# A change to a kernel

A Trainium2 kernel in raw Bass. Each change is traced through the code before it is run; then its result is given, and at the end why.

## The inputs

From the reference program:

~~~python
D_MODEL = 1024
BATCH = 1
SEQ = 256
DEPTH = 2
DH = 64
QBLK = 128
NSA_HEADS = 8
NSA_GROUPS = 2
NSA_R = NSA_HEADS // NSA_GROUPS
L_CMP = 32
D_CMP = 16
CMP_HIDDEN = 128
L_SLC = 64
N_SEL = 8
WINDOW = 512
MLA_HEADS = 4
MLA_NOPE = 64
MLA_ROPE = 32
MLA_V = 64
MLA_Q_LORA = 384
MLA_KV_LORA = 128
ROPE_THETA = 10000.0
FOX_HEADS = 4
XA_HEADS = 4
MEM_LEN = 256
D_FF = 4 * D_MODEL
T5_BUCKETS = 32
T5_MAX_DIST = 128
NSA_W = NSA_HEADS * DH
NSA_KV = NSA_GROUPS * DH
MLA_W = MLA_HEADS * MLA_V
FOX_W = FOX_HEADS * DH
XA_W = XA_HEADS * DH
IN_SIZES = (NSA_W, NSA_KV, NSA_KV, NSA_KV, NSA_KV, NSA_KV, NSA_KV, 3 * NSA_HEADS,
            MLA_Q_LORA, MLA_KV_LORA, MLA_ROPE,
            FOX_W, FOX_W, FOX_W, FOX_HEADS)
N_IN = sum(IN_SIZES)
DN_ALPHA = (2 * DEPTH) ** 0.25
DN_BETA = (8 * DEPTH) ** -0.25
LN_EPS = 1e-5
RMS_EPS = 1e-6
NEG = -1e30
FORCE = 1e4
BRANCH_W = D_MODEL // 2
N_BRANCHES = 3
POOL_WINDOWS = (2, 4, 8, 16)
POOL_GROUPS = 4
RET_HEADS = 4
RET_CHUNK = 128
def setup_inputs(seed=0):
    out = dict(first_inputs(seed))
    for name, value in second_inputs(seed + 1).items():
        if name != "x":
            out[name + "_2"] = value
    return out
def setup_inputs(seed=0):
    import zlib
    import numpy as np
    out = dict(_drawn_inputs(seed))
    spreads = {}
    factors = {'cmp_pe': 6.588,
     'mla_q_norm': 8.0,
     'mla_kv_norm': 8.0,
     'b_ada_2': 4.66,
     'pool_scale_2': 3.999,
     'ret_norm_g_2': 6.827,
     'rwkv_w2_2': 7.319,
     'rwkv_a0_2': 7.826,
     'rwkv_k_k_2': 3.738,
     'rwkv_k_a_2': 3.877,
     'rwkv_ln_w_2': 7.105,
     'rwkv_ln_b_2': 43.423}
    for name, (base, spread) in spreads.items():
        noise = np.random.default_rng([zlib.crc32(name.encode()), seed]).standard_normal(out[name].shape)
        drawn = base * np.exp(spread * noise) if base else spread * noise
        out[name] = __import__('jax').numpy.asarray(drawn.astype(out[name].dtype))
    for name, factor in factors.items():
        out[name] = (out[name] * factor).astype(out[name].dtype)
    return out
~~~

## The kernel

This version passes the check below. Parts that the changes do not touch are left out, as marked.

~~~python
import collections
from contextlib import ExitStack
import numpy as np
import concourse.bass as bass
from concourse import mybir
F32 = mybir.dt.float32
I32 = mybir.dt.int32
F32R = mybir.dt.float32r
ALU = mybir.AluOpType
ACT = mybir.ActivationFunctionType
AX = mybir.AxisListType.X
L = 2
# ... lines 13 to 18 left out
    table, at = {}, 0
# ... lines 20 to 31 left out
C2O, C2N = offsets(C2)
# ... lines 33 to 52 left out
NARROW = {"misc": 512, "rw6": 1024}
FIRST = """misc fq fk fv cq0 cq1 nq0 nq1 kskw vsvw cmpk cmpv g0_0 g0_1 g0_2 g0_3 g1_0 g1_1 g1_2
# ... lines 55 to 57 left out
SECOND = """rw6 rw0 rw1 rw2 rw3 rw4 rw5 rq0 rq1 rk0 rk1 u0 u1 rv0 rv1 rg0 rg1 pg0 pg1
         wg0 wg1 h0_0 h0_1 h0_2 h0_3 h1_0 h1_1 h1_2 h1_3 h2_0 h2_1 h2_2 h2_3 bw0_0 bw0_1 bw1_0 bw1_1
         bw2_0 bw2_1 out0 out1 out2 out3"""
LATER = FIRST.replace("misc fq", "fq misc")
PLAN = [(l, key, NARROW.get(key, PW)) for parts in ((FIRST, LATER), (SECOND, SECOND)) for l in range(L)
        for key in parts[l].split()]
PIECE = {(l, key): n for n, (l, key, width) in enumerate(PLAN)}
WINDOWED = FIRST.split()
POOL_LOW = set(WINDOWED[WINDOWED.index("cq1"):WINDOWED.index("mix2")])
def low_on_pool(n):
# ... lines 68 to 74 stand in the diff
    if key in ("misc", "fq", "fk", "fv", "xq", "xo") or key[0:2] in ("rw", "rq", "rk", "rv", "rg", "pg", "wg") \
            or key in ("u0", "u1"):
        return n + 1
    if key in LAST_PAIR:
        return PIECE[l, LAST_PAIR[key]]
# ... lines 80 to 88 left out
    def now(self):
        return self.sem, self.n
    def mark(self, *name):
        self.table[name if len(name) > 1 else name[0]] = (self.sem, self.n)
# ... lines 93 to 102 left out
    def wait_ge(self, sem, n):
        if self.met.get(id(sem), 0) < n:
            self.met[id(sem)] = n
            self.e.wait_ge(sem, n)
# ... lines 107 to 124 left out
    def take(self, w, *name, keep=False):
        b = self.order.pop(0)
        if not keep:
            self.order.append(b)
        return self.hold(w, b, name)
# ... lines 130 to 147 left out
    def free(self, name, at):
        self.freed.setdefault(name, {})[id(at[0])] = at
def v(ap, **k):
    names = list(k)
    return ap.rearrange("p (" + " ".join(names) + ") -> p " + " ".join(names), **{a: b for a, b in k.items() if b})
def f32(a):
    return a.bitcast(F32)
class Mem:
    def __init__(self, nc, ctx):
        def sb(stack, name, cols):
            return stack.enter_context(nc.sbuf_tensor(name, [128, cols], F32))[:, :]
# ... lines 159 to 164 left out
        self.X = pair(ctx, "X", k=8, n=256)
        self.cg = cg = sb(ctx, "cg", CGN)
        G = lambda n: cg[:, CGO[n][0]:CGO[n][1]]
# ... lines 168 to 171 left out
        self.x3 = v(x, t=2, c=1024)
        self.small = sb(ctx, "small", 160)
# ... lines 174 to 178 left out
        self.cst = v(sb(ctx, "cst", 36 * L), l=L, c=36)
        s1 = ExitStack()
        S = lambda n, c: sb(s1, n, c)
# ... lines 182 to 189 left out
        self.bias = v(S("bias", 2048), h=8, k=256)
        self.rows = rows = S("rows", 2048)
        xh = S("xh", 2048)
        self.xh3 = v(xh, t=2, c=1024)
# ... lines 194 to 244 left out
        S = lambda n, c: sb(s2, n, c)
        self.c2 = c2 = S("c2", C2O["dm"][0])
# ... lines 247 to 250 left out
        self.grow = S("grow", 1024)
        self.mt = S("mt", 1024)
# ... lines 253 to 257 left out
        self.bt = v(S("bt_", 1024), c=4, n=256)
        self.kt = v(S("kt_", 1024), c=4, n=256)
# ... lines 260 to 265 left out
        self.sc2 = S("sc2", 160)
# ... lines 267 to 271 left out
        self.dm = v(late[:, 0:1536], h=4, n=384)
        self.pm0 = v(late[:, 1536:2560], g=4, n=256)
        self.pm1 = v(late[:, 2560:3072], g=4, n=128)
        self.fgr = self.AR.rearrange("p c n a k -> p (c n a k)")[:, 0:1024]
# ... lines 276 to 283 left out
        self.Z = [Zone(Z) for Z in zs]
# ... lines 285 to 288 left out
        self.xs = v(z(10, 4), t=2, c=1024)
        self.turn = [z(n, 1) for n in range(14, 18)]
# ... lines 291 to 337 left out
def jobs2():
    names = [f"{n}{j}" for n in ("rq", "rk", "u", "rv", "rg", "pg", "wg") for j in range(2)]
    first = [[n] for n in names]
# ... lines 341 to 363 left out
class Engines:
    def __init__(self, nc, ctx, A, out):
        sem = lambda n: ctx.enter_context(nc.semaphore(n))
        self.A, self.out = A, out
        self.mem = Mem(nc, ctx)
        self.psum = Psum(ctx.enter_context(nc.psum_tensor("ps", [128, 8, 512], F32)))
# ... lines 370 to 375 left out
        self.at = collections.defaultdict(lambda: (None, 0))
        self.done = collections.defaultdict(lambda: (None, 0))
# ... lines 378 to 382 left out
        self.here = {n: Arrival(s, self.at) for n, s in self.sems.items() if n not in
                     ("tensor", "vector", "scalar", "gpsimd")}
    def raw(self, n):
# ... lines 386 to 388 left out
def tensor_program(w, K):
    e, M, P, ps, at, done = w.e, K.mem, K.tensor, K.psum, K.at, K.done
    ident, ui, X = M.ident, M.ui, M.X
# ... lines 392 to 397 left out
    def turn(o, a):
        return e.transpose(o, a, ident[0:a.shape[0], 0:a.shape[0]])
# ... lines 400 to 403 left out
    def gemmT(l, name, key, xT, x_at, widths=(128, 128), nk=8, k0=0, ncol=256, col0=0, frees=True):
# ... lines 405 to 431 left out
    def gemmN(l, name, key, xT, x_at, ncol=256):
# ... lines 433 to 443 left out
    def wide(l, name, key, j, xT, x_at, first=True, last=True, tiles=(0, 1)):
        kh, ch = j // 2, j % 2
# ... lines 446 to 460 left out
    def wide_all(l, name, keys, xT, x_at, first=True, last=True):
# ... lines 462 to 467 left out
    def turn_x(src, name, *x_at):
        for i in range(2):
            for c in range(0, 8, 2):
                t = ps[(*name, c // 2)] if i else ps.take(w, *name, c // 2, keep=True)
                w.wait_ge(*at[x_at[c // 4][i]])
                for m in range(2):
                    last = turn(t[:, (m * 2 + i) * 128:(m * 2 + i + 1) * 128], src[:, i, (c + m) * 128:(c + m + 1) * 128])
                if i:
                    last.then_inc(*P(*name, c // 2))
                    ps.give(*name, c // 2)
# ... lines 478 to 509 left out
        nt, S = key_tiles(u), M.Sr[slot(l, u)]
# ... lines 511 to 726 left out
        for ch in range(2):
# ... lines 728 to 776 left out
    def job2(l, name):
        if name[0] == "h":
            gemm_half(l, name[0:4], name[0:4], int(name[5]), X, ("X", "h", l))
        elif name == "pr":
            P.mark("X read", l)
        elif name[0:2] == "bw":
            bq, hf, m = int(name[2]), int(name[4]), int(name[6])
            gemmT(l, ("bw", bq, 2 * hf + m), name[0:5], X, ("PR", l), nk=4, k0=4 * bq, ncol=512, col0=256 * m, frees=m == 1)
        elif name[0:2] in ("rg", "pg", "wg"):
            gemmT(l, name, name, X, ("X", "h", l))
        else:
            gemmN(l, name, name, X, ("X", "h", l))
    def retention_scores(l, h):
        Z = M.Z[l]
        t = ps.take(w, "ST", h, l)
        for i in range(2):
            w.wait_ge(*at["qT", i, l])
            w.wait_ge(*at["kT", i, l])
        mm(t[:, 0:256], Z.kTr[:, h, 0:128], Z.qTr[:, h, :], True, True)
# ... lines 796 to 802 stand in the diff
        jobs.fill()
        w2a2 = M.v2b[:, 512:1024]
        w.wait_ge(*at["v2b", l])
# ... lines 806 to 819 left out
        for c in range(4):
            last = mm(t[0:8, 0:256], M.hsel[:, c, :], M.kt[:, c, :], c == 0, c == 3)
# ... lines 822 to 945 left out
        Z = M.Z[l]
# ... lines 947 to 953 left out
        Z = M.Z[l]
# ... lines 955 to 1053 left out
def vector_program(w, K):
    e, M, V, ps, at, done = w.e, K.mem, K.vector, K.psum, K.at, K.done
    X, x3, xh3, small, ui = M.X, M.x3, M.xh3, M.small, M.ui
# ... lines 1057 to 1059 left out
    def split_to(n, half=1):
        while state["split"] <= min(2 * n + half, 2 * len(PLAN) - 1):
            m, h = divmod(state["split"], 2)
            state["split"] += 1
            if not low_on_pool(m):
                raw, (hi, lo), c = K.raw(m), K.part(m), PLAN[m][2] // 2
                w.wait_ge(*at["hi", m, h])
                e.tensor_tensor(lo[:, h * c:h * c + c], raw[:, h * c:h * c + c], f32(hi[:, h * c:h * c + c]),
                                ALU.subtract).then_inc(*V("low", m, h))
    def use(l, key):
        split_to(ahead(PIECE[l, key]))
    def use_half(l, name):
        key, m = name.split(".")
        split_to(PIECE[l, key] + 1 + int(m))
    def bank(*name):
        w.wait_ge(*done[name if len(name) > 1 else name[0]])
        return ps[name]
    def low(raw, hl, *name):
        return e.tensor_tensor(hl[1], raw, f32(hl[0]), ALU.subtract).then_inc(*V(*name))
# ... lines 1079 to 1081 left out
    def residual(l, name, i, ch):
        o, t = x3[:, i, ch * 512:(ch + 1) * 512], bank(name, i, ch, l)
        e.scalar_tensor_tensor(out=o, in0=o, scalar=ALPHA, in1=t[:, :], op0=ALU.mult, op1=ALU.add).then_inc(*V())
        ps.free((name, i, ch, l), V.now())
        w.wait_ge(*V.now())
        stats(i, ch)
    def stats(i, ch):
        q = 64 + 24 * i + 6 * ch
        e.bn_stats(small[:, q:q + 6], x3[:, i, ch * 512:(ch + 1) * 512]).then_inc(*V())
    def variance(l, n, i):
        s, name = small, f"ln{n}"
        w.wait_ge(*V.now())
        e.bn_aggr(s[:, 24 + 2 * i:26 + 2 * i], s[:, 64 + 24 * i:76 + 24 * i]).then_inc(*V())
        w.wait_ge(*V.now())
        e.tensor_scalar(s[:, 28 + i:29 + i], s[:, 25 + 2 * i:26 + 2 * i], 1e-5, None, ALU.add).then_inc(*V("var", name, i, l))
# ... lines 1097 to 1109 left out
    def add_and_norm(l, name, n, following):
        for i in range(2):
            for ch in range(2):
                residual(l, name, i, ch)
                if i and ch == 0:
                    normalize(l, n, 0)
                    split_to(following, 0)
            variance(l, n, i)
        normalize(l, n, 1)
        split_to(following)
# ... lines 1120 to 1126 left out
    def turned(src, dst, g, b, raws):
        for c in range(0, 8, 2):
            raw = v(raws[c // 2], c=2, n=256)
            if c % 4 == 0:
                t = bank(*src, c // 2)
                for m in range(2):
                    e.tensor_scalar(raw[:, m, :], t[:, m * 256:(m + 1) * 256], g[:, c + m:c + m + 1],
                                    b[:, c + m:c + m + 1], ALU.mult, ALU.add).then_inc(*V("Xraw", *dst, c // 2))
                ps.free((*src, c // 2), V.now())
        for c in range(0, 8, 2):
            raw = v(raws[c // 2], c=2, n=256)
            w.wait_ge(*at[("Xhi",) + dst + (c // 2,)])
            low(raw, [h[:, c:c + 2, :] for h in X], *dst, c // 2)
# ... lines 1140 to 1169 left out
    def soften(l, u):
# ... lines 1171 to 1179 left out
        S = M.Sr[slot(l, u)][:, :, 0:nk]
        scale = float(96 ** -0.5) if u[0] == "m" else 0.125
# ... lines 1182 to 1185 left out
        e.tensor_reduce(column(M.nmv, u), S, AX, ALU.max, negate=True).then_inc(*V("max", u, l))
# ... lines 1187 to 1257 left out
    def cmp_hidden(l, s_):
        t = bank(f"h{s_}", l)
        ga, gb, bias = M.hs[:, 320:350], M.hs[:, 352:382], M.hs[:, 350:351]
# ... lines 1261 to 1305 left out
                e.tensor_copy(M.bias[:, 2 * i:2 * i + 2, :], bank("bias", i)[:, :]).then_inc(*V("bias", i))
# ... lines 1307 to 1381 left out
        e.tensor_tensor(v(M.xtmp, h=8, d=64), v(t[:, :], h=8, d=64), ri.unsqueeze(2).to_broadcast([128, 8, 64]),
                        ALU.mult).then_inc(*V())
# ... lines 1384 to 1407 left out
    def mixer(l):
# ... lines 1409 to 1429 left out
        for bq in (2, 1, 0):
            for j in range(4):
# ... lines 1432 to 1442 left out
                else:
                    tmp = M.Pr[k % 2]
# ... lines 1445 to 1484 left out
        for ch in range(2):
# ... lines 1486 to 1496 left out
    def angles():
        small_, cs, tmp = small, M.cs, M.Pr[0]
# ... lines 1499 to 1525 left out
    def small_constants(l):
# ... lines 1527 to 1536 left out
        e.tensor_scalar(c[:, 32:36], second_vectors(l, "ka"), -1.0, 1.0, ALU.mult, ALU.add).then_inc(*V("cst", l))
# ... lines 1538 to 1544 left out
    def modulation(l, t):
        o = M.ada[t % ADA_SLOTS]
        w.wait_ge(*at["ada", l, t])
        e.scalar_tensor_tensor(out=o, in0=o, scalar=0.5, in1=M.crow, op0=ALU.mult, op1=ALU.mult,
                               accum_out=M.adac[:, 24 * l + t:24 * l + t + 1]).then_inc(*V("ada sum", l, t))
    def mlp(l):
        for g in range(4):
            for j in range(4 * g, 4 * g + 4):
                use(l, f"up{j}")
                raw = M.raws[j % 2]
                hv = v(raw, c=2, n=256)
# ... lines 1556 to 1558 left out
                low(hv, [h[:, 2 * (j % 4):2 * (j % 4) + 2, :] for h in M.A1], "h", l, g, j % 4)
# ... lines 1560 to 1563 left out
            for j in range(4):
                use(l, f"dn{j}_{g}")
                if g < 3:
                    modulation(l, 8 * g + 4 + j)
                elif j == 0:
                    small_constants(l)
# ... lines 1570 to 1587 stand in the diff
    for l in range(L):
        mixer(l)
        cross(l)
        mlp(l)
    V.mark("v", "first block")
    sc2 = M.sc2
    def begins(what, l):
# ... lines 1595 to 1615 stand in the diff
        elif name == "pr":
            for n, src, k in (("P", M.sgP, 0), ("R", M.sgR, 4)):
                w.wait_ge(*at["PRhi", n, l])
                e.tensor_tensor(X[1][:, k:k + 4, :], src, f32(X[0][:, k:k + 4, :]), ALU.subtract).then_inc(
# ... lines 1620 to 1624 left out
        elif name[0:2] in ("rg", "pg", "wg"):
            use(l, name)
# ... lines 1627 to 1649 left out
    def headnorm(banks, name, n, d, eps, dsts):
        nh = n * len(banks)
        st, mv = sc2[:, 48:48 + 6 * nh], sc2[:, 100:100 + 2 * nh]
# ... lines 1653 to 1659 left out
        for h in range(nh):
            e.bn_aggr(mv[:, 2 * h:2 * h + 2], st[:, 6 * h:6 * h + 6]).then_inc(*V())
        w.wait_ge(*V.now())
        e.tensor_scalar(va, mv2[:, :, 1], eps, None, ALU.add).then_inc(*V("hvar", *name))
        for b, dst in zip(banks, dsts):
            k = n * banks.index(b)
            e.tensor_tensor(dst, v(ps[b][:, 0:n * d], h=n, d=d), mv2[:, k:k + n, 0].unsqueeze(2).to_broadcast([128, n, d]),
                            ALU.subtract).then_inc(*V())
# ... lines 1668 to 1672 left out
                last.then_inc(*V())
            last = e.tensor_tensor(dst, dst, rv[:, k * n:k * n + n].unsqueeze(2).to_broadcast([128, n, d]), ALU.mult)
        return last
# ... lines 1676 to 1691 stand in the diff
        prev = 0
        for j in (6, 0, 1, 2, 3, 4, 5):
            nch = 2 if j < 6 else 1
            use(l, f"rw{j}")
            dst = (M.r4, M.k4, M.v4)[j // 2][:, 2 * (j % 2):2 * (j % 2) + 2, :] if j < 6 else Z.wa.unsqueeze(1)
            w.wait_ge(*at["praw", j, l])
            e.tensor_tensor(dst, Z.praw[:, 0:nch, 0:256], Z.praw[:, 0:nch, 1:257], ALU.subtract).then_inc(*V())
# ... lines 1699 to 1706 left out
        lw, cu, aa, r4, k4, v4, ee, bt, kt = M.lw, M.cu, M.aa, M.r4, M.k4, M.v4, Z.ee, M.bt, M.kt
        e.tensor_scalar(lw, lw, -0.5 * EH, -0.5 * EH, ALU.mult, ALU.add).then_inc(*V())
        w.wait_ge(*V.now())
        for c in range(4):
            for i in range(2):
                n_ = slice(i * 128, (i + 1) * 128)
                e.tensor_tensor_scan(cu[:, c, n_], ui[:, 128:256], lw[:, c, n_], 0.0, ALU.mult, ALU.add).then_inc(*V())
# ... lines 1714 to 1717 left out
        e.tensor_tensor(sS, cu8[:, :, 0, 127], cu8[:, :, 0, 63], ALU.subtract).then_inc(*V())
# ... lines 1719 to 1723 left out
        e.tensor_tensor(cu_f, cu_f, mid.unsqueeze(2).to_broadcast([128, 8, 128]), ALU.subtract).then_inc(*V("cm", l))
# ... lines 1725 to 1820 left out
    def turn_y(l, i):
        n_ = slice(i * 128, (i + 1) * 128)
# ... lines 1823 to 1830 left out
    def rwkv_low(l, i):
        n_ = slice(i * 128, (i + 1) * 128)
# ... lines 1833 to 1839 left out
    def chunk(l, i, jobs):
        Z = M.Z[l]
# ... lines 1842 to 1902 left out
        if i == 0:
            w.wait_ge(*at["sS", l])
            for q in range(2):
                t = bank("S1", q, l)
                e.tensor_tensor(M.S1[:, 2 * q:2 * q + 2, :], v(t[:, 0:128], c=2, d=64),
                                sc2[:, 36 + 2 * q:38 + 2 * q].unsqueeze(2).to_broadcast([128, 2, 64]), ALU.mult).then_inc(*V("S1", l))
                ps.free(("S1", q, l), V.now())
        w.wait_ge(*done["chunk", i, l])
# ... lines 1911 to 1919 stand in the diff
        for i in range(2):
            chunk(l, i, jobs)
        turn_y(l, 1)
# ... lines 1923 to 1925 left out
        V.mark("A2", l, 1)
        jobs.rest()
        for j in range(4):
# ... lines 1929 to 1955 stand in the diff
    state = {"split": 0}
    def act(o, a, f, **k):
        return e.activation(o, a, f, **k)
    def copy(o, a):
        return e.activation(o, a, ACT.Copy)
    def split_to(n):
        while state["split"] <= min(n, len(PLAN) - 1):
            m = state["split"]
            state["split"] += 1
            raw, hi, c = K.raw(m), K.part(m)[0], PLAN[m][2] // 2
            w.wait_ge(*at["piece", m])
            if m >= SPLIT:
                w.wait_ge(*done["piece", m - SPLIT])
            for h in range(2):
                copy(hi[:, h * c:h * c + c], raw[:, h * c:h * c + c]).then_inc(*S("hi", m, h))
    def use(l, key):
        split_to(ahead(PIECE[l, key]))
    def use_half(l, name):
        key, m = name.split(".")
        split_to(PIECE[l, key] + 1 + int(m))
    def bank(*name):
        w.wait_ge(*done[name if len(name) > 1 else name[0]])
        return ps[name]
    def copy_out(l, name, dst, src):
        copy(dst, src).then_inc(*S(name, l))
        ps.free((name, l), S.now())
    def layernorm(l, n):
        name = f"ln{n}"
        if n == 0:
            w.wait_ge(*done["OT", 3, l])
        else:
            w.wait_ge(*done["T", f"ln{n - 1}", l, 3])
            w.wait_ge(*at["x", f"ln{n - 1}", l])
        for i, h in ((0, 0), (0, 1), (1, 1)):
            c = slice(512 * h, 512 * h + 512)
            w.wait_ge(*at["shift", name, i, l])
            act(xh3[:, i, c], x3[:, i, c], ACT.Identity, scale=small[:, 30 + i:31 + i], bias=small[:, i:i + 1]).then_inc(
                *S("xh", i, h, name, l))
    def turned(src, dst, g, b, raws):
        def take(c):
            t = bank(*src, c // 2)
            raw = v(raws[c // 2], c=2, n=256)
            for m in range(2):
                act(raw[:, m, :], t[:, m * 256:(m + 1) * 256], ACT.Identity, scale=g[:, c + m:c + m + 1],
                    bias=b[:, c + m:c + m + 1]).then_inc(*S())
            ps.free((*src, c // 2), S.now())
        def high(c):
            if c % 4:
                w.wait_ge(*S.now())
            else:
                w.wait_ge(*at[("Xraw",) + dst + (c // 2,)])
            copy(X[0][:, c:c + 2, :], v(raws[c // 2], c=2, n=256)).then_inc(*S(*(("Xhi",) + dst + (c // 2,))))
        take(2)
        high(0)
        high(2)
        take(6)
        high(4)
        high(6)
# ... lines 2014 to 2055 left out
        act(az, az, ACT.Exp, scale=-1.0).then_inc(*S())
        w.wait_ge(*at["cg"])
        w.wait_ge(*S.now())
        act(az, az, ACT.Ln, bias=M.one).then_inc(*S("softplus", l))
        w.wait_ge(*at["misc", l])
        act(M.gt, M.misc[:, :, 32:56], ACT.Tanh, scale=0.5).then_inc(*S("tanh gt", l))
    def mla_norm(l):
# ... lines 2063 to 2065 left out
        for i in range(2):
            for m, (a, b, n) in enumerate(spans):
                act(M.xtmp[:, a:b], M.cq[:, i, a:b], ACT.Square, scale=float(n ** -0.5),
                    accum_out=small[:, 32 + 2 * i + m:33 + 2 * i + m]).then_inc(*S("sumsq", l))
# ... lines 2070 to 2152 left out
    def cross(l):
# ... lines 2154 to 2158 left out
        act(M.xq, v(bank("xq", l)[:, :], c=2, n=256), ACT.Copy, scale=0.125).then_inc(*S("xq", l))
# ... lines 2160 to 2171 left out
    def turned_cross(l, i):
        copy(M.A1[0][:, 0:2, i * 128:(i + 1) * 128], v(bank("xOT", i, l)[:, 0:256], c=2, n=128)).then_inc(*S("xOThi", i, l))
    def mlp(l):
        for g in range(4):
            for j in range(4 * g, 4 * g + 4):
                use(l, f"up{j}")
# ... lines 2178 to 2182 left out
                if j == 0:
                    w.wait_ge(*at["c", l])
                    for h in range(2):
                        act(M.Sr[h].rearrange("p j k -> p (j k)"), M.crow[:, 512 * h:512 * h + 512], ACT.Tanh,
                            scale=0.5).then_inc(*S("tanh c", l))
                ps.free((("up", j), l), S.now())
                w.wait_ge(*at["square", j, l])
                copy(M.A1[0][:, 2 * (j % 4):2 * (j % 4) + 2, :], hv).then_inc(*S("hhi", j, l))
            for j in range(4):
                use(l, f"dn{j}_{g}")
                if (l, g, j) == (0, 1, 0):
                    w.wait_ge(*at["angles"])
# ... lines 2195 to 2210 stand in the diff
    for l in range(L):
        mixer(l)
        cross(l)
        mlp(l)
    S.mark("s", "first block")
    def begins(what, l):
        w.wait_ge(*done[what, l])
        for q in "vg":
            w.wait_ge(*at[q, what, l])
    def job2(l, name):
        if name[0] == "h":
            use_half(l, name)
            if name[5] == "1":
                b, j, key = int(name[1]), int(name[3]), name[0:4]
                t = bank(key, l)
                begins("ph3", l)
                act(M.gates2[:, b, 2 * j:2 * j + 2, :], v(t[:, :], c=2, n=256), ACT.Tanh, scale=0.5).then_inc(*S("gates2", l))
                ps.free((key, l), S.now())
        elif name == "pr":
            w.wait_ge(*done["X read", l])
            w.wait_ge(*at["oP", l])
            copy(X[0][:, 0:4, :], M.sgP).then_inc(*S("PRhi", "P", l))
            w.wait_ge(*at["oR", l])
            copy(X[0][:, 4:8, :], M.sgR).then_inc(*S("PRhi", "R", l))
        elif name[0:2] == "bw":
            use_half(l, name)
        elif name[0:2] in ("rg", "pg", "wg"):
            use(l, name)
# ... lines 2239 to 2241 left out
            act(o, v(t[:, :], c=2, n=256), ACT.Tanh, scale=0.5).then_inc(*S("silu", name, l))
        else:
            use(l, name)
            Z, j = M.Z[l], int(name[-1])
            dst = {"rq": Z.rq3, "rk": Z.rk3, "u": Z.u3, "rv": Z.rv3}[name[:-1]]
            copy_out(l, name, dst[:, :, j * 256:(j + 1) * 256], v(bank(name, l)[:, :], t=2, c=256))
# ... lines 2248 to 2262 stand in the diff
            use(l, f"rw{j}")
            t = bank(("rw", j), l)
            w.wait_ge(*at[mixed])
            copy(Z.praw[:, 0:nch, 1:257], v(t[:, :], c=2, n=256)[:, 0:nch, :]).then_inc(*S("praw", j, l))
# ... lines 2267 to 2271 left out
        for cp in range(2):
            for n, dst, hb in (("lw", M.lw, c_[:, 24:28]), ("aa", M.aa, c_[:, 28:32])):
                t = bank(n, cp, l)
                for m in range(2):
                    c = 2 * cp + m
                    act(dst[:, c, :], t[:, m * 256:(m + 1) * 256], ACT.Tanh, scale=0.5, bias=hb[:, c:c + 1]).then_inc(
# ... lines 2278 to 2288 left out
        act(M.kt, M.bt, ACT.Square).then_inc(*S("kk2", l))
        jobs.fill()
        w.wait_ge(*at["n8 in", l])
        act(Z.n8, Z.n8, ACT.Sqrt).then_inc(*S("n8 root", l))
# ... lines 2293 to 2297 left out
        act(ee, M.cu, ACT.Exp, scale=-1.0).then_inc(*S("e-", l))
# ... lines 2299 to 2317 left out
        for hf in range(2):
            copy(M.grow[:, hf * 512:(hf + 1) * 512], bank("grow", hf, l)[:, :]).then_inc(*S("grow", l))
# ... lines 2320 to 2325 left out
    def rwkv_high(l, i):
        n_ = slice(i * 128, (i + 1) * 128)
        w.wait_ge(*at["oW", i, l])
        copy(M.A2[l][0][:, :, n_], M.sgW[:, :, n_]).then_inc(*S("A2hi", i, l))
    for l in range(L):
# ... lines 2331 to 2333 left out
        for i in range(2):
            for n in range(SLOTS):
                jobs.fill()
                if (i, n) == (0, 3):
                    w.wait_ge(*at["gated", l])
                    for c in range(4):
                        act(M.sgW[:, c, :], M.sgW[:, c, :], ACT.Copy, scale=M.v2[:, lnw + c:lnw + c + 1]).then_inc(*S("scaled", l))
# ... lines 2341 to 2345 left out
        for hf in range(2):
            use(l, f"bw2_{hf}")
            for j in (2 * hf, 2 * hf + 1):
                w.wait_ge(*at["merged2", 2, j, l])
                w.wait_ge(*done["PR read", l])
# ... lines 2351 to 2356 stand in the diff
    state = {"split": 0}
    def split_to(n):
        while state["split"] <= min(n, len(PLAN) - 1):
            m = state["split"]
            state["split"] += 1
            if low_on_pool(m):
                raw, (hi, lo), c = K.raw(m), K.part(m), PLAN[m][2] // 2
                for h in range(2):
                    w.wait_ge(*at["hi", m, h])
                    for a in range(h * c, h * c + c, 512):
                        o = slice(a, min(a + 512, h * c + c))
                        e.tensor_tensor(lo[:, o], raw[:, o], f32(hi[:, o]), ALU.subtract).then_inc(*G("low", m, h))
    def use(l, key):
        split_to(ahead(PIECE[l, key]))
    def use_half(l, name):
        key, m = name.split(".")
        split_to(PIECE[l, key] + 1 + int(m))
    def root(o, a, n):
        return e.tensor_tensor(o, a, M.negh.to_broadcast([128, n]), ALU.pow)
    def load_rows(l, n):
        e.dma_start(M.rows.rearrange("p (a c) -> p a c", a=2), A["lnrow"][l, n].partition_broadcast(128)).then_inc(
            *here["rows"]("rows", n, l))
    def job1(l, name):
        key = PROJ_T.get(name) or PROJ_N.get(name) or name
        if "." in name:
            use_half(l, name)
        elif (l, key) in PIECE:
            use(l, key)
    def layernorm(l, n):
        for i in range(2):
            w.wait_ge(*at["var", f"ln{n}", i, l])
            root(small[:, 30 + i:31 + i], small[:, 28 + i:29 + i], 1).then_inc(*G("rstd", f"ln{n}", i, l))
    def norm_rows(l, n):
        w.wait_ge(*((at["low", PIECE[l, "xo"], 1], at["ada sum", l, ADA - 1])[n] if n < 2 else at["low", PIECE[l + 1, "fv"], 1]))
        w.wait_ge(*at["rows", n, l])
# ... lines 2392 to 2402 left out
    def mixer(l):
# ... lines 2404 to 2416 left out
        if l == 0:
            w.wait_ge(*at["table"])
            e.dma_start(K.scr, M.hid[0:8, 1024:1536]).then_inc(*here["scr"]("scr"))
# ... lines 2420 to 2422 left out
            e.dma_start(M.toep, src).then_inc(*here["toep"]("toep"))
# ... lines 2424 to 2427 left out
        root(small[:, 36:40], small[:, 36:40], 4).then_inc(*G("crstd", l))
# ... lines 2429 to 2431 left out
        for b in (3, 2, 0, 1):
            use(l, f"br{b}")
        w.wait_ge(*at["merged", l])
        load_rows(l, 0)
        for j in range(4):
            use(l, f"mix{j}")
    e.dma_start(M.v1, A["v1"]).then_inc(*here["v1"]("v1"))
    w.wait_ge(*at["cg"])
    for l in range(L):
        mixer(l)
        layernorm(l, 0)
# ... lines 2443 to 2456 stand in the diff
        for q in "vs":
            w.wait_ge(*at[q, what, l])
    def rotate(l):
        Z = M.Z[l]
        a, b = (v(M.grow[:, 512 * k:512 * k + 512], h=4, s=2, d=64) for k in range(2))
        w.wait_ge(*at["cs"])
        for src, n in ((Z.rq3, "rq"), (Z.rk3, "rk")):
            w.wait_ge(*at[n + "0", l])
            w.wait_ge(*at[n + "1", l])
            for i in range(2):
# ... lines 2467 to 2474 left out
                e.tensor_tensor(s4[:, :, 0, :], a[:, :, 0, :], b[:, :, 1, :], ALU.subtract).then_inc(*G())
                e.tensor_tensor(s4[:, :, 1, :], b[:, :, 0, :], a[:, :, 1, :], ALU.add).then_inc(*G("rot", l))
    def job2(l, name):
        if "." in name:
            use_half(l, name)
        elif name != "pr":
            use(l, name)
        if name == "rk1":
            rotate(l)
# ... lines 2484 to 2501 stand in the diff
        w.wait_ge(*at["tanh aa", 1, l])
        e.tensor_scalar(M.aa, M.aa, 0.5, 0.5, ALU.mult, ALU.add).then_inc(*G("aa", l))
        for _ in range(5):
            jobs.fill()
        w.wait_ge(*at["bt a", l])
        c_, ka = M.cst[:, l, 32:36], V2N * l + V2O["ka"][0]
        for c in range(4):
            e.tensor_scalar(M.aa[:, c, :], M.aa[:, c, :], M.v2[:, ka + c:ka + c + 1], c_[:, c:c + 1], ALU.mult,
# ... lines 2510 to 2517 left out
        w.wait_ge(*done["turned", l])
        e.memset(Z.gb_flat, 0.0).then_inc(*G())
        unit = M.unit.unsqueeze(1).to_broadcast([128, 8, 64])
        w.wait_ge(*at["c2"])
# ... lines 2522 to 2524 left out
        w.wait_ge(*done["scored", l])
# ... lines 2526 to 2533 left out
        begins("ph3", l)
# ... lines 2535 to 2538 left out
            headnorm(8, "y", i, l)
            jobs.fill()
        G.mark("g", "end2", l)
# ... lines 2542 to 2551 stand in the diff
    def load_to(n):
        while state["piece"] <= min(n, len(PLAN) - 1):
            m = state["piece"]
            state["piece"] += 1
            if m >= RAW:
                w.wait_ge(*at["low", m - RAW, 1])
            l, key, width = PLAN[m]
            e.dma_start(K.raw(m), A["w"][PK[l, key], :, 0:width]).then_inc(*here[f"piece{m % RAW}"]("piece", m))
    def load(name, dst, src, *step):
        e.dma_start(dst, src).then_inc(*here[name](*(step or (name,))))
    def load_ada(l, t):
        load(f"ada{t % ADA_SLOTS}", M.ada[t % ADA_SLOTS], A["ada"][l, t], "ada", l, t)
    load("xT0", M.xTr[:, 0:4, :], A["xT"][:, 0:4, :])
    load_to(0)
    load("xT1", M.xTr[:, 4:8, :], A["xT"][:, 4:8, :])
    load_to(2)
    load("cg", M.cg, A["cg"])
    load("v2", M.v2, A["v2"])
# ... lines 2570 to 2573 left out
    for l in range(L):
        load_to(PIECE[l, "fv"] + 2)
        if l == 0:
            w.wait_ge(*at["X", "in", 3])
        else:
            w.wait_ge(*done["piece", PIECE[l - 1, "dn3_3"]])
# ... lines 2580 to 2616 left out
def build(nc, A, out):
    with ExitStack() as ctx:
        K = Engines(nc, ctx, A, out)
        for program in (tensor_program, vector_program, scalar_program, gpsimd_program, sync_program):
            program(Port(Count()), K)
        K.at, K.done = ({k: a for k, a in t.items() if a[0] is not None} for t in (K.at, K.done))
        K.restart()
        block = ctx.enter_context(nc.Block())
# ... lines 2625 to 2639 left out
def constants():
    f = np.float32
    P = 128
# ... lines 2643 to 2683 left out
    c2 = np.zeros((P, C2N), f)
# ... lines 2685 to 2687 left out
    both = lambda a: np.concatenate([a, a], 0)
# ... lines 2689 to 2698 left out
    dm = np.zeros((P, 4, 384), f)
# ... lines 2700 to 2710 left out
        M = ((j[:, None] <= i[None, :]) & (j[:, None] > i[None, :] - w)) / np.minimum(i + 1, w)[None, :] \
# ... lines 2712 to 2718 left out
def host_layout(I):
    cg, c1, c2, oh = constants()
# ... lines 2721 to 2729 left out
    nq, nkc, nvc, nks, nvs, nkw, nvw, ng, cq, ckv, kr, fq, fk, fv, ff = [slice(o[i], o[i + 1]) for i in range(15)]
# ... lines 2731 to 2736 left out
    for l in range(L):
# ... lines 2738 to 2742 left out
        for key, c in (("cmpk", wi[:, nkc]), ("cmpv", wi[:, nvc])):
# ... lines 2744 to 2758 left out
        for j in range(4):
            r_, c_ = slice(512 * (j // 2), 512 * (j // 2) + 512), slice(512 * (j % 2), 512 * (j % 2) + 512)
# ... lines 2761 to 2771 left out
        for n, key in enumerate(("u", "pg", "rq", "rk", "rv", "rg")):
# ... lines 2773 to 2800 left out
        for n, key in (("w0", "rwkv_w0_2"), ("a0", "rwkv_a0_2"), ("kk", "rwkv_k_k_2"), ("ka", "rwkv_k_a_2"),
                       ("lnw", "rwkv_ln_w_2"), ("lnb", "rwkv_ln_b_2")):
# ... lines 2803 to 2808 left out
    C = np.ascontiguousarray
    return dict(w=W, uq=uq, w1=w1, ada=ada, cg=cg, c1=c1, c2=c2, oh=oh, v1=C(v1.reshape(128, -1)), v2=C(v2.reshape(128, -1)), v2b=v2b, x=C(nat(I["x"])), xT=C(trn(I["x"])),
                memT=C(trn(I["mem"])), lnrow=C(np.stack([I["ln_g"], I["ln_b"]], axis=2)), c=C(I["c_2"][0]),
                pos=C(I["positions_2"][0].reshape(2, 128).T),
                fg=C(I["final_g_2"]))
def kernel(**inputs):
# ... lines 2815 to 2819 left out
    A = {}
    for k, a in arrays.items():
        A[k] = nc.dram_tensor(f"in_{k}", a.shape, _mybir.dt.from_np(a.dtype), kind="ExternalInput").ap()
# ... lines 2823 to 2827 left out
~~~

## The check

Each version is built for the chip and then run in the instruction-level simulator with its race detector on. The run must end, and the outputs must be finite and agree with the reference within bounds. A version can fail by a data race, a semaphore race, a deadlock, NaN or inf, wrong values, a read of memory that it has not written, or a refusal by the build. The simulator fills memory that was never written with NaN and refuses most reads of bytes that still belong to an earlier tile.

## Change 1, to the kernel above

~~~diff
--- before.py
+++ after.py
@@ -68,7 +68,7 @@
     l, key, width = PLAN[n]
     if key in WINDOWED:
         return key in POOL_LOW
-    return key[0] in "hbo" and key != "h0_0" or key == "rw0" or (key, l) == ("rw6", 1)
+    return key[0] in "hb" and key != "h0_0" or key in ("rw6", "rw0")
 LAST_PAIR = {"mix2": "mix3", "mix3": "mix3", "dn2_3": "dn3_3", "dn3_3": "dn3_3", "out2": "out3", "out3": "out3"}
 def ahead(n):
     l, key, width = PLAN[n]
@@ -796,7 +796,13 @@
         mm(t[:, 256:384], Z.kTr[:, h, 128:256], Z.qTr[:, h, 128:256], True, True).then_inc(*P("ST", h, l))
     def prepare(l, jobs):
         Z = M.Z[l]
-        turn_x(Z.xs, ("T", "h", l), *[[("xs", 0, h, l), ("xs", 1, h, l)] for h in range(2)])
+        for i in range(2):
+            for q in range(2):
+                t = ps.take(w, "T", "h", l, i, q)
+                w.wait_ge(*at["xs", i, q, l])
+                for m in range(4):
+                    last = turn(t[:, m * 128:(m + 1) * 128], Z.xs[:, i, (4 * q + m) * 128:(4 * q + m + 1) * 128])
+                last.then_inc(*P("T", "h", l, i, q))
         for j in (6, 0, 1, 2, 3, 4, 5):
             nch = 2 if j < 6 else 1
             gemmT(l, ("rw", j), f"rw{j}", X, ("X", "h", l), widths=(128,) * nch, ncol=128 * nch)
@@ -1570,18 +1576,67 @@
                 if (l, g, j) == (0, 1, 0):
                     angles()
         w.wait_ge(*at["x", "ln1", l])
-        add_and_norm(l, "dn", 2, PIECE[(l + 1, "fq") if l < L - 1 else (0, "rw6")])
         if l < L - 1:
+            add_and_norm(l, "dn", 2, PIECE[l + 1, "fq"])
             norm_turned(l, 2)
             return
+        for ch in range(2):
+            residual(l, "dn", 0, ch)
+        last_norm(l, 0)
+        residual(l, "dn", 1, 0)
+        sum_squares(0, 0)
+        scale_rows(0, 0)
+        residual(l, "dn", 1, 1)
+        last_norm(l, 1)
+        enter(0)
+    def last_norm(l, i):
+        variance(l, 2, i)
         w.wait_ge(*at["rows", 2, l])
-        for i, h in ((1, 0), (1, 1), (0, 1)):
+        begun = []
+        for h in range(2):
             c = slice(512 * h, 512 * h + 512)
-            w.wait_ge(*at["xh", i, h, "ln2", l])
-            e.tensor_tensor(x3[:, i, c], xh3[:, i, c], M.rows[:, c], ALU.mult).then_inc(*V())
-            w.wait_ge(*V.now())
-            e.tensor_tensor(x3[:, i, c], x3[:, i, c], M.rows[:, 1024 + 512 * h:1536 + 512 * h],
-                            ALU.add).then_inc(*V("x", i, h, "fast"))
+            e.scalar_tensor_tensor(out=x3[:, i, c], in0=x3[:, i, c], scalar=small[:, 24 + 2 * i:25 + 2 * i], in1=M.rows[:, c],
+                                   op0=ALU.subtract, op1=ALU.mult).then_inc(*V())
+            begun.append(V.now())
+        w.wait_ge(*at["rstd", "ln2", i, l])
+        for h in range(2):
+            c = slice(512 * h, 512 * h + 512)
+            w.wait_ge(*begun[h])
+            e.scalar_tensor_tensor(out=x3[:, i, c], in0=x3[:, i, c], scalar=small[:, 30 + i:31 + i],
+                                   in1=M.rows[:, 1024 + 512 * h:1536 + 512 * h], op0=ALU.mult, op1=ALU.add).then_inc(
+                *V("x done", i, h, 0))
+    def sum_squares(b, i):
+        w.wait_ge(*at["squares", i, b])
+        q = small[:, 36 + 2 * i:38 + 2 * i]
+        e.scalar_tensor_tensor(out=M.sc2[:, 2 + i:3 + i], in0=q[:, 0:1], scalar=1e-6, in1=q[:, 1:2], op0=ALU.add,
+                               op1=ALU.add).then_inc(*V("rvar", i, b))
+    def scale_rows(b, i):
+        w.wait_ge(*at["rrstd", i, b])
+        e.tensor_scalar(M.Z[b].xs[:, i, 0:512], x3[:, i, 0:512], M.sc2[:, 4 + i:5 + i], None, ALU.mult).then_inc(
+            *V("xs", i, 0, b))
+    def modulate(b, i):
+        c_ = M.cst[:, b, :]
+        for q in range(2):
+            t, raw = bank("T", "h", b, i, q), v(M.Z[b].turn[2 * i + q], c=4, n=128)
+            for m in range(2):
+                c = 4 * q + m
+                e.tensor_scalar(raw[:, m, :], t[:, m * 128:(m + 1) * 128], c_[:, 8 + c:9 + c], c_[:, c:c + 1], ALU.mult,
+                                ALU.add).then_inc(*V("Xraw", "h", b, i, q))
+            ps.free(("T", "h", b, i, q), V.now())
+    def low_of(b, i, q):
+        n_ = slice(i * 128, (i + 1) * 128)
+        w.wait_ge(*at["Xhi", "h", b, i, q])
+        low(v(M.Z[b].turn[2 * i + q], c=4, n=128), [h[:, 4 * q:4 * q + 4, n_] for h in X], "X", "h", b, 2 * q)
+        V.mark("X", "h", b, 2 * q + 1)
+    def enter(b):
+        modulate(b, 0)
+        sum_squares(b, 1)
+        low_of(b, 0, 0)
+        scale_rows(b, 1)
+        low_of(b, 0, 1)
+        modulate(b, 1)
+        for q in range(2):
+            low_of(b, 1, q)
     for j in range(4):
         w.wait_ge(*at["Xhi", "in", j])
         low(M.xTr[:, 2 * j:2 * j + 2, :], [h[:, 2 * j:2 * j + 2, :] for h in X], "X", "in", j)
@@ -1595,21 +1650,6 @@
         w.wait_ge(*done[what, l])
         for q in "sg":
             w.wait_ge(*at[q, what, l])
-    def rms(first):
-        if first:
-            q4 = v(small[:, 36:40], i=2, h=2)
-            w.wait_ge(*at["squares"])
-            e.tensor_tensor(sc2[:, 2:4], q4[:, :, 0], q4[:, :, 1], ALU.add).then_inc(*V())
-            w.wait_ge(*V.now())
-            return e.tensor_scalar(sc2[:, 2:4], sc2[:, 2:4], 1e-6, None, ALU.add)
-        w.wait_ge(*V.now())
-        for i in range(2):
-            e.bn_aggr(small[:, 24 + 2 * i:26 + 2 * i], small[:, 64 + 24 * i:76 + 24 * i]).then_inc(*V())
-        mv = v(small[:, 24:28], i=2, a=2)
-        w.wait_ge(*V.now())
-        e.tensor_tensor(sc2[:, 2:4], mv[:, :, 0], mv[:, :, 0], ALU.mult).then_inc(*V())
-        w.wait_ge(*V.now())
-        return e.scalar_tensor_tensor(out=sc2[:, 2:4], in0=sc2[:, 2:4], scalar=1e-6, in1=mv[:, :, 1], op0=ALU.add, op1=ALU.add)
     def job2(l, name):
         if name[0] == "h":
             use_half(l, name)
@@ -1676,16 +1716,10 @@
     def prepare(l, jobs):
         Z = M.Z[l]
         V.mark("v", "begin", l)
-        rms(l == 0).then_inc(*V("rvar", l))
-        w.wait_ge(*at["rrstd", l])
-        if l:
-            begins("begin", l)
-        for h in range(2):
-            c = slice(512 * h, 512 * h + 512)
-            e.tensor_scalar(Z.xs[:, 0, c], x3[:, 0, c], sc2[:, 4:5], None, ALU.mult).then_inc(*V("xs", 0, h, l))
-        split_to(PIECE[l, "rw0"])
-        c_ = M.cst[:, l, :]
-        turned(("T", "h", l), ("X", "h", l), c_[:, 8:16], c_[:, 0:8], Z.turn)
+        if l == 0:
+            w.wait_ge(*done["first block"])
+            for q in "sg":
+                w.wait_ge(*at[q, "first block"])
         w.wait_ge(*V.now())
         e.memset(Z.praw[:, :, 0:1], 0.0).then_inc(*V("mixed", -1, l))
         begins("begin", l)
@@ -1911,9 +1945,19 @@
         headnorm([("y", q, i, l) for q in range(2)], ("y", i, l), 4, 64, 64e-5,
                  [v((M.bN, M.kN)[i][:, 256 * q:256 * q + 256], h=4, d=64) for q in range(2)]).then_inc(*V("yW", i, l))
         jobs.fill()
-    w.wait_ge(*done["first block"])
-    for q in "sg":
-        w.wait_ge(*at[q, "first block"])
+    def combine(l, i, ch):
+        t, tmp = bank("out", i, ch, l), (M.bt, M.kt)[ch].rearrange("p c n -> p (c n)")[:, 512 * i:512 * i + 512]
+        w.wait_ge(*at["grow", l])
+        e.tensor_tensor(tmp, t[:, :], M.grow[:, ch * 512:(ch + 1) * 512], ALU.mult).then_inc(*V())
+        ps.free(("out", i, ch, l), V.now())
+        o = x3[:, i, ch * 512:(ch + 1) * 512]
+        w.wait_ge(*V.now())
+        e.tensor_tensor(o, o, tmp, ALU.add).then_inc(*V("x done", i, ch, l + 1))
+    def finish(i):
+        w.wait_ge(*at["rrstd", i, L])
+        w.wait_ge(*at["fg"])
+        e.scalar_tensor_tensor(out=x3[:, i, :], in0=x3[:, i, :], scalar=sc2[:, 4 + i:5 + i], in1=M.fgr, op0=ALU.mult,
+                               op1=ALU.mult).then_inc(*V("out", i))
     for l in range(L):
         jobs = Jobs(jobs2(), lambda name: job2(l, name))
         prepare(l, jobs)
@@ -1929,27 +1973,21 @@
             if j % 2 == 0:
                 use(l, f"bw2_{j // 2}")
             merge(l, 2, j)
-        otmp = [t.rearrange("p c n -> p (c n)") for t in (M.bt, M.kt)]
         for j in range(4):
             use(l, f"out{j}")
-        for i in range(2):
-            for ch in range(2):
-                t = bank("out", i, ch, l)
-                tmp = otmp[ch][:, 512 * i:512 * i + 512]
-                w.wait_ge(*at["grow", l])
-                e.tensor_tensor(tmp, t[:, :], M.grow[:, ch * 512:(ch + 1) * 512], ALU.mult).then_inc(*V())
-                ps.free(("out", i, ch, l), V.now())
-                o = x3[:, i, ch * 512:(ch + 1) * 512]
-                w.wait_ge(*V.now())
-                e.tensor_tensor(o, o, tmp, ALU.add).then_inc(*V())
-                w.wait_ge(*V.now())
-                stats(i, ch)
-    rms(False).then_inc(*V("rvar", L))
-    w.wait_ge(*at["rrstd", L])
-    w.wait_ge(*at["fg"])
-    for i in range(2):
-        e.scalar_tensor_tensor(out=x3[:, i, :], in0=x3[:, i, :], scalar=sc2[:, 4 + i:5 + i], in1=M.fgr, op0=ALU.mult,
-                               op1=ALU.mult).then_inc(*V("out", i))
+        for ch in range(2):
+            combine(l, 0, ch)
+        sum_squares(l + 1, 0)
+        if l < L - 1:
+            scale_rows(l + 1, 0)
+        combine(l, 1, 0)
+        if l == L - 1:
+            finish(0)
+        combine(l, 1, 1)
+        if l < L - 1:
+            enter(l + 1)
+    sum_squares(L, 1)
+    finish(1)
 def scalar_program(w, K):
     e, M, S, ps, at, done = w.e, K.mem, K.scalar, K.psum, K.at, K.done
     X, x3, xh3, small = M.X, M.x3, M.xh3, M.small
@@ -2195,16 +2233,47 @@
                     act(M.cs[:, 1], v(M.Pr[0][:, 0:128], t=2, d=64), ACT.Sin).then_inc(*S())
                     w.wait_ge(*at["turned angles"])
                     act(M.cs[:, 0], v(M.Pr[0][:, 128:256], t=2, d=64), ACT.Sin).then_inc(*S("cs"))
-        split_to(PIECE[(l + 1, "fq") if l < L - 1 else (0, "rw6")])
-        layernorm(l, 2)
         if l < L - 1:
+            split_to(PIECE[l + 1, "fq"])
+            layernorm(l, 2)
             norm_turned(l, 2)
-            return
-        for i, h in ((1, 0), (1, 1), (0, 1), (0, 0)):
+    def squares(b, i):
+        for h in range(2):
             c = slice(512 * h, 512 * h + 512)
-            w.wait_ge(*at["x", i, h, "fast"])
-            act(xh3[:, i, c], x3[:, i, c], ACT.Square, scale=1 / 32,
-                accum_out=small[:, 36 + 2 * i + h:37 + 2 * i + h]).then_inc(*S("squares"))
+            w.wait_ge(*at["x done", i, h, b])
+            act(M.mt[:, c] if b else xh3[:, i, c], x3[:, i, c], ACT.Square, scale=1 / 32,
+                accum_out=small[:, 36 + 2 * i + h:37 + 2 * i + h]).then_inc(*S("squares", i, b))
+    def scale_rows(b, i):
+        w.wait_ge(*at["rrstd", i, b])
+        act(M.Z[b].xs[:, i, 512:1024], x3[:, i, 512:1024], ACT.Copy, scale=M.sc2[:, 4 + i:5 + i]).then_inc(*S("xs", i, 1, b))
+    def modulate(b, i):
+        c_ = M.cst[:, b, :]
+        w.wait_ge(*at["cst", b])
+        for q in range(2):
+            t, raw = bank("T", "h", b, i, q), v(M.Z[b].turn[2 * i + q], c=4, n=128)
+            for m in (2, 3):
+                c = 4 * q + m
+                act(raw[:, m, :], t[:, m * 128:(m + 1) * 128], ACT.Identity, scale=c_[:, 8 + c:9 + c],
+                    bias=c_[:, c:c + 1]).then_inc(*S())
+            ps.free(("T", "h", b, i, q), S.now())
+    def high_of(b, i, q):
+        w.wait_ge(*S.now())
+        w.wait_ge(*at["Xraw", "h", b, i, q])
+        copy(X[0][:, 4 * q:4 * q + 4, i * 128:(i + 1) * 128], v(M.Z[b].turn[2 * i + q], c=4, n=128)).then_inc(
+            *S("Xhi", "h", b, i, q))
+    def enter(b):
+        split_to(PIECE[b, "rw6"])
+        squares(b, 0)
+        scale_rows(b, 0)
+        split_to(PIECE[b, "rw0"])
+        modulate(b, 0)
+        squares(b, 1)
+        high_of(b, 0, 0)
+        scale_rows(b, 1)
+        high_of(b, 0, 1)
+        modulate(b, 1)
+        for q in range(2):
+            high_of(b, 1, q)
     for j in range(4):
         w.wait_ge(*at[f"xT{j // 2}"])
         copy(X[0][:, 2 * j:2 * j + 2, :], M.xTr[:, 2 * j:2 * j + 2, :]).then_inc(*S("Xhi", "in", j))
@@ -2248,15 +2317,9 @@
     def prepare(l, jobs):
         Z = M.Z[l]
         S.mark("s", "begin", l)
-        w.wait_ge(*at["rrstd", l])
+        enter(l)
+        c_ = M.cst[:, l, :]
         begins("begin", l)
-        for h in range(2):
-            c = slice(512 * h, 512 * h + 512)
-            act(Z.xs[:, 1, c], x3[:, 1, c], ACT.Copy, scale=M.sc2[:, 5:6]).then_inc(*S("xs", 1, h, l))
-        split_to(PIECE[l, "rw0"])
-        c_ = M.cst[:, l, :]
-        w.wait_ge(*at["cst", l])
-        turned(("T", "h", l), ("X", "h", l), c_[:, 8:16], c_[:, 0:8], Z.turn)
         mixed = ("mixed", -1, l)
         for j in (6, 0, 1, 2, 3, 4, 5):
             nch = 2 if j < 6 else 1
@@ -2351,6 +2414,8 @@
                 copy(X[0][:, 2 * j:2 * j + 2, :], v(M.mgx[j], c=2, n=256)).then_inc(*S("mghi2", l, j))
         for j in range(4):
             use(l, f"out{j}")
+    for i in range(2):
+        squares(L, i)
 def gpsimd_program(w, K):
     e, M, G, ps, at, done, A, here = w.e, K.mem, K.gpsimd, K.psum, K.at, K.done, K.A, K.here
     x3, xh3, small, sc2 = M.x3, M.xh3, M.small, M.sc2
@@ -2443,14 +2508,15 @@
         norm_rows(l, 0)
         layernorm(l, 1)
         norm_rows(l, 1)
-        layernorm(l, 2)
         if l < L - 1:
+            layernorm(l, 2)
             norm_rows(l, 2)
-    w.wait_ge(*at["rows", 2, L - 1])
-    w.wait_ge(*at["xh", 0, 0, "ln2", L - 1])
-    e.tensor_tensor(x3[:, 0, 0:512], xh3[:, 0, 0:512], M.rows[:, 0:512], ALU.mult).then_inc(*G())
-    w.wait_ge(*G.now())
-    e.tensor_tensor(x3[:, 0, 0:512], x3[:, 0, 0:512], M.rows[:, 1024:1536], ALU.add).then_inc(*G("x", 0, 0, "fast"))
+    def row_scale(b, i):
+        w.wait_ge(*at["rvar", i, b])
+        root(M.sc2[:, 4 + i:5 + i], M.sc2[:, 2 + i:3 + i], 1).then_inc(*G("rrstd", i, b))
+    def last_scale(i):
+        w.wait_ge(*at["var", "ln2", i, L - 1])
+        root(small[:, 30 + i:31 + i], small[:, 28 + i:29 + i], 1).then_inc(*G("rstd", "ln2", i, L - 1))
     G.mark("g", "first block")
     def begins(what, l):
         w.wait_ge(*done[what, l])
@@ -2484,18 +2550,24 @@
     def headnorm(nh, *name):
         w.wait_ge(*at["hvar", *name])
         root(sc2[:, 130:130 + nh], sc2[:, 120:120 + nh], nh).then_inc(*G("hrstd", *name))
-    w.wait_ge(*done["first block"])
-    for q in "vs":
-        w.wait_ge(*at[q, "first block"])
-    e.dma_start(M.c2, A["c2"][:, 0:C2O["dm"][0]]).then_inc(*here["c2"]("c2"))
     for l in range(L):
         Z = M.Z[l]
         jobs = Jobs(jobs2(), lambda name: job2(l, name))
         G.mark("g", "begin", l)
-        w.wait_ge(*at["rvar", l])
-        root(sc2[:, 4:6], sc2[:, 2:4], 2).then_inc(*G("rrstd", l))
+        if l == 0:
+            last_scale(0)
+        row_scale(l, 0)
+        split_to(PIECE[l, "rw6"])
+        if l == 0:
+            last_scale(1)
+        row_scale(l, 1)
         split_to(PIECE[l, "rw0"])
         begins("begin", l)
+        if l == 0:
+            w.wait_ge(*done["first block"])
+            for q in "vs":
+                w.wait_ge(*at[q, "first block"])
+            e.dma_start(M.c2, A["c2"][:, 0:C2O["dm"][0]]).then_inc(*here["c2"]("c2"))
         e.dma_start(M.v2b, A["v2b"][l]).then_inc(*here["v2b"]("v2b", l))
         jobs.fill()
         jobs.fill()
@@ -2542,10 +2614,8 @@
         jobs.rest()
         for hf in range(2):
             use(l, f"bw2_{hf}")
-        for j in range(4):
-            use(l, f"out{j}")
-    w.wait_ge(*at["rvar", L])
-    root(sc2[:, 4:6], sc2[:, 2:4], 2).then_inc(*G("rrstd", L))
+    for i in range(2):
+        row_scale(L, i)
 def sync_program(w, K):
     e, M, at, done, A, here = w.e, K.mem, K.at, K.done, K.A, K.here
     state = {"piece": 0}
~~~

### Trace

1. The hunks, in the order of the diff.
 - `low_on_pool`: the `out*` pieces move from Pool to Vector, and `rw6` and `rw0` of both layers go to Pool.
 - Tensor `prepare`: `turn_x` becomes four takes `("T","h",l,i,q)`, each one PSUM bank with 4 transposes of 128 columns.
 - Vector `mlp`: the last norm becomes `last_norm`, in place on `x3`. New helpers are `sum_squares`, `scale_rows`, `modulate`, `low_of` and `enter`.
 - Vector `rms` goes. `prepare` loses its `xs` and `turned` work, and the first-block waits move into it.
 - Vector `combine` and `finish` replace the final loops.
 - Scalar: `squares`, `scale_rows`, `modulate`, `high_of` and `enter`. `M.mt` is scratch for b>0.
 - Pool: `row_scale` and `last_scale`; the c2 load moves after the new work; the `out` uses go.

2. Piece splitting. Could an `out` low have no writer? Vector runs `for j in range(4): use(l, f"out{j}")` before `combine`. `rw6` and `rw0` are written by Pool's `split_to(PIECE[l, "rw6"])` and `split_to(PIECE[l, "rw0"])`. Scalar gives the highs at the start of `enter` and after `scale_rows(b, 0)`. Each low has a writer.

3. Last norm, i=0. `variance(l, 2, 0)` waits for the stats, writes the mean to small[24] and marks var. Pool's `last_scale(0)` writes small[30] from small[28]. Vector forms (x-mean)*g, then waits for `rstd`, then `begun[h]`, then forms *rstd+b. The offsets 0..1023 and 1024..2047 of `M.rows` match `load_rows` with a=2. The scalars are [P,1] and all operands are SBUF. The arithmetic is right, and `w.wait_ge(*begun[h])` closes the same-engine read after write.

4. Mean square. Scalar accumulates (x/32)^2 for h=0,1 into small[36+2i+h]. `sum_squares` adds both columns and 1e-6 into sc2[2+i], and Pool's root goes to sc2[4+i]. With 1024 columns the sum is the mean square. `S("squares", i, b)` keeps the later of two increments, so Vector waits for both halves. Correct.

5. Does reusing `M.mt[:, c]` for i=0 and i=1 race on Scalar? Both writers are Scalar activations on one queue, and nothing printed reads mt as squares. Before its second write Scalar waits for `x done` of i=1, which follows Vector's `sum_squares(b, 0)` and so its wait for `squares` of i=0. The kernel's `mla_norm` also writes `M.xtmp[:, a:b]` twice, but there `w.wait_ge(*S.now())` follows each write. Whether an earlier reader of `mt` on another engine is still active cannot be traced in full, since its users are left out. For b=1 Scalar has waited for `x done`, which follows Vector's earlier work.

6. Deadlock trip, b=0. Vector: residuals 00 and 01, `last_norm(0)`, residual 10, `sum_squares(0,0)`. Scalar: split rw6, squares(0,0). Pool: last_scale(0), row_scale(0,0), split rw6, last_scale(1), row_scale(0,1). Pool's split waits only for Scalar's highs, which come first in `enter`. Vector's `scale_rows` then gets rrstd. Residual 11 and `last_norm(1)` get rstd from last_scale(1). Tensor transposes i=0 after `xs` 0,0 from Vector and 0,1 from Scalar. No cycle appears.

7. `enter`, both engines. Vector does modulate(0) then waits for squares(b,1). Scalar does modulate(0), squares(b,1), then `high_of(b,0,0)`, which needs Vector's `Xraw` from modulate(0). Vector's `low_of` waits for `Xhi`. Both then wait for Pool's rrstd(1), whose rvar Vector gave before `low_of`. Tensor's i=1 transposes follow, then modulate(1). For b=1 Vector has already done combine(1,1), so squares(1,1) has its input. No cycle here either.

8. PSUM bank names. The PSUM tensor `ps` is [128, 8, 512] fp32, so one take is one bank of 2 KiB. Tensor fills t[:, 0:512] with m=0..3 and the last transpose increments. Both readers wait for `done["T","h",b,i,q]`. The next taker sees both frees, since `freed` is keyed by semaphore.

9. Who reads that bank, and when? Vector's `modulate` has `for m in range(2)` over `t[:, m * 128:(m + 1) * 128]`, columns 0..255. Scalar's has `for m in (2, 3)`, columns 256..511 of the same `t`. Take b=0, i=0, q=0: after Tensor's increment, Vector starts m=0 and Scalar starts m=2. Does a wait order them? Scalar waits only for `cst` and `done`. Its `Xraw` wait is in `high_of`, after both q. Vector has no wait on Scalar between `bank` and its reads; `Xhi` comes later in `low_of`. Both have just passed rrstd(0,0), and in this phase wait for the same event. The middle trip q=1 and the last trip b=1, i=1, q=1 have the same shape.

10. Does it matter that the columns differ? The Trainium skill's page "PSUM — Partial Sum Buffer" says that ScalarE and VectorE accesses to one bank and 32-partition quadrant at once collide, reads against reads at disjoint columns included, and that hardware does not arbitrate. Both reads cover all 128 partitions. The removed calls gave whole banks to one engine: Vector took c//2 = 0 and 2 under `if c % 4 == 0`, Scalar did `take(2)` and `take(6)`, banks 1 and 3. The change loses that separation.

11. SBUF side of `modulate`: raw m=0,1 by Vector and m=2,3 by Scalar are disjoint. `high_of` waits for `S.now()` and `Xraw`, and `low_of` waits for `Xhi`. X of the previous use was read by Tensor before the T transposes in program order, and `done["T",...]` covers it. Closed.

12. Memory of the second stack. `sc2` and the zone tiles are now written before `done["first block"]`. Vector has waited for Scalar's squares and Pool's rrstd by the time it writes `xs`, but its write of sc2[2] comes before the rrstd wait. Scalar still writes `xh3[:, 1]` and Vector still reads `M.rows` afterwards. Which first-stack bytes lie under `sc2`, `xs` and `turn` is in lines left out; no finding rests on it.

13. Final part. `finish(0)` waits for rrstd(0,L), hence squares(L,0) has read x3[:,0], before the in-place write. combine(1,1) precedes squares(L,1), and `sum_squares(L,1)` precedes Pool's row_scale(L,1). Closed.

14. Weighing. Values and wait cycles trace clean. The one printed fault is step 9: unordered Vector and Scalar reads of one PSUM bank, released by the same Tensor increment, met first in `modulate(0, 0)`. The overlay in step 12 could also show as a race if it failed. The forecast is a bank conflict; what stays open is whether the checker counts two reads of disjoint columns.

Verdict before the run: it fails with a data race (chance of passing: 42 in 100).

### Result

The version failed with a data race.

~~~text
PsumBankConflict: PSUM bank conflict (core 0): DVE READ(ps) and the earlier Activation READ(ps) both use PSUM bank 3, partitions 0-31, and nothing orders them: the earlier instruction is Activation instruction #636 and engine DVE is only synchronized with Activation instructions through #631.
Prior Instruction I-17354 : ACT Activation out=[dt.float32@Z0_set+7552:[[9216, 128], [1, 128]]] in=[dt.float32@ps_set+1920:[[4096, 128], [1, 128]], dt.float32@cst_set+3:[[72, 128], [1, 1]], dt.float32@cst_set+11:[[72, 128], [1, 1]], 0] func=ActivationFunctionType.Identity  update:S[scalar_done]++1
Current Instruction I-15126 : DVE TensorScalarPtr wait:S[tensor_done]>=420 out=[dt.float32@Z0_set+7168:[[9216, 128], [1, 128]]] in=[dt.float32@ps_set+1536:[[4096, 128], [1, 128]], dt.float32@cst_set+8:[[72, 128], [1, 1]], dt.float32@cst_set:[[72, 128], [1, 1]]] op0=AluOpType.mult reverse0=False op1=AluOpType.add reverse1=False apply_transpose=False is_tensor_scalar_addr=False is_scalar_tensor_tensor=False is_tensor_tensor_scan=False negate_second_output=False  update:S[vector_done]++1
~~~

## Trying a fix

Step 9 found this fault. `ps_set+1536` is Vector's m=0 and `ps_set+1920` Scalar's m=3 of bank 3, for b=0, i=0, q=0. Each `modulate` must take whole banks: q=0 for Vector, q=1 for Scalar, with `high_of` waiting for `Xraw` only at q=0.

~~~diff
--- before.py
+++ after.py
@@ -1617,7 +1617,7 @@
     def modulate(b, i):
         c_ = M.cst[:, b, :]
-        for q in range(2):
+        for q in (0,):
             t, raw = bank("T", "h", b, i, q), v(M.Z[b].turn[2 * i + q], c=4, n=128)
-            for m in range(2):
+            for m in range(4):
                 c = 4 * q + m
                 e.tensor_scalar(raw[:, m, :], t[:, m * 128:(m + 1) * 128], c_[:, 8 + c:9 + c], c_[:, c:c + 1], ALU.mult,
@@ -2250,7 +2250,7 @@
         c_ = M.cst[:, b, :]
         w.wait_ge(*at["cst", b])
-        for q in range(2):
+        for q in (1,):
             t, raw = bank("T", "h", b, i, q), v(M.Z[b].turn[2 * i + q], c=4, n=128)
-            for m in (2, 3):
+            for m in range(4):
                 c = 4 * q + m
                 act(raw[:, m, :], t[:, m * 128:(m + 1) * 128], ACT.Identity, scale=c_[:, 8 + c:9 + c],
@@ -2259,5 +2259,6 @@
     def high_of(b, i, q):
         w.wait_ge(*S.now())
-        w.wait_ge(*at["Xraw", "h", b, i, q])
+        if q == 0:
+            w.wait_ge(*at["Xraw", "h", b, i, q])
         copy(X[0][:, 4 * q:4 * q + 4, i * 128:(i + 1) * 128], v(M.Z[b].turn[2 * i + q], c=4, n=128)).then_inc(
             *S("Xhi", "h", b, i, q))
~~~

Every T bank now has one reader and one free, for both b and both i. Four operations per engine and call remain, so the counts hold. At q=1 `high_of` waits for Scalar's own writes, and `low_of` follows `Xhi`. No new wait cycle appears. The remaining risk is a hidden second fault: the early writes of `xs` and `turn` for i=1 over first-stack bytes, whose layout is left out. Chance of passing: 69 in 100.

The patched version passed the check.

The run confirms the cure in the simulator; the patched version was not run on a chip. Vector and Scalar still share the modulation, now by whole banks, and no wait between their reads was added. What it gives up is the split of one bank's columns between two engines. The forecast's hidden second fault, a guess at a left-out layout, did not show. The hunks were tested only together.

## Why change 1 failed

The rule is per bank and 32-partition quadrant, reads against reads included, and the Trainium skill's PSUM page states it.

The kernel before the change was protected by whole banks, one for each tile of `turn_x`: Vector took tiles 0 and 2, and Scalar's `take(2)` and `take(6)` took tiles 1 and 3.

The fault can show on a chip: that page reports `PSUM_COLLISION` and wrong read data for this engine pairing when accesses overlap. Whether they overlap here was not measured.

The trace in hindsight. Steps 9 and 10 decided it.

Step 1 is false in "`rw6` and `rw0` of both layers go to Pool": the old line already had `key == "rw0"` and `(key, l) == ("rw6", 1)`, so only layer 0's `rw6` moves.

Step 9 is false in "Both have just passed rrstd(0,0)": after that wait Vector still runs `residual(l, "dn", 1, 1)` and `last_norm(l, 1)`, which waits for `rstd` of i=1, before `modulate(b, 0)`. The missing order stands regardless.

The doubt left by step 14, whether two reads of disjoint columns count, is settled: they do. Steps 5 and 12 left questions open on left-out users and overlays. The patched version keeps those accesses and passed the simulator check.

To carry over. When a change lets two of the Tensor, Vector and Scalar engines access PSUM in the same phase, check that they touch different banks or different 32-partition quadrants, or that a wait orders them. Disjoint columns of one bank and quadrant still conflict, even for two reads.
